# Modulated transformer block with rotary masked attention and squared-ReLU feed-forward

A Trainium2 kernel in Tile, and a series of changes to it. Each change is traced through the code, then its result is given.

The `Stream` object `S` keeps one queue of `[128, 2048]` loads, which `nc.sync` brings into `raw` tiles. ScalarE copies each half of a weight tile to an F32R tile, `wh` unless the load is kept in a `g4` or `g4b` tile, VectorE subtracts that copy to give the remainder `wl`, and TensorE adds three products of high and low parts. Modulation loads stand in the same queue and are used up by their own `step`. The first phase is written in the order that `first_order()` computes; after it, each `S.main()` call serves the next pair of halves by count. All PSUM tiles share the eight slots of the tag `bank`, and Tile derives the semaphores from the reads and writes of the tiles.

## The inputs

The reference program's inputs, by name, type and shape:

~~~text
x: float32 [1, 256, 2048]
c: float32 [1, 2048]
positions: int32 [1, 256]
attn_w_qkv: float32 [1, 2048, 3072]
attn_b_qkv: float32 [1, 3072]
attn_sink: float32 [1, 32]
attn_w_o: float32 [1, 2048, 2048]
attn_b_o: float32 [1, 2048]
mlstm_w_in: float32 [0, 2048, 6160]
mlstm_b_in: float32 [0, 6160]
mlstm_norm_w: float32 [0, 2048]
mlstm_w_o: float32 [0, 2048, 2048]
mlstm_b_o: float32 [0, 2048]
mod_w: float32 [1, 2048, 12288]
mod_b: float32 [1, 12288]
mlp_w1: float32 [1, 2048, 8192]
mlp_b1: float32 [1, 8192]
mlp_w2: float32 [1, 8192, 2048]
mlp_b2: float32 [1, 2048]
ln_mix_g: float32 [1, 2048]
ln_mix_b: float32 [1, 2048]
ln_mlp_g: float32 [1, 2048]
ln_mlp_b: float32 [1, 2048]
~~~

## The kernel

This version passes the check below. Parts that the changes do not touch are left out, as marked.

~~~python
import math
from contextlib import ExitStack
import numpy as np
import concourse.bass as bass
import concourse.tile as tile
from concourse import mybir
from concourse._compat import with_exitstack
from concourse.masks import make_identity
F32 = mybir.dt.float32
F32R = mybir.dt.float32r
I32 = mybir.dt.int32
AF = mybir.ActivationFunctionType
OP = mybir.AluOpType
AX = mybir.AxisListType
PSUM = bass.MemoryType.PSUM
D = 2048
S = 256
NT = S // 128
NK = D // 128
QKV = 3072
FF = 8192
DH = 64
NH = 32
ALPHA = 2.0 ** 0.25
LN_EPS = 1e-5
NEG = -1.0e30
BLK = 4
PRE = 2
OUT_AT = 5
X_AT = 11
SLOT_FILL = (1, 1, 1, 1, 1, 1, 1, 2, 2, 2, 2, 2, 2, 2, 2, 2, 2, 2, 2, 2, 1, 0, 0)
MIXG = (1,) * 16
MIXP = tuple(int(k < 4 or k % 2) for k in range(16))
FFG = (4, 4, 4, 4)
FFP = (2, 2, 4, 0)
GMP = 1
CORD = [4, 0, 5, 1, 2, 3]
UNITS = [(k, p) for k in range(NK) for p in range(3)]
RAWS = 5
MORE = 3
NHIGH = 5
NLOW = 5
VECS = 2
def mod_chunks():
    out = []
    for which, sizes, prods in (("m", MIXG, MIXP), ("f", FFG, FFP)):
        k0 = 0
        for nk, p in zip(sizes, prods):
            out += [("w" + which, p, k0, i) for i in range(2 * p)]
            out += [("c" + which, n, k, 0) for k in range(k0 + p, k0 + nk) for n in range(2)]
            k0 += nk
    for which, p in (("m", GMP), ("f", 0)):
        out += [("rg" + which, h, i, 0) for h in range(p) for i in range(8)]
        out += [("cg" + which, 0, k, 0) for k in range(8 * p, NK)]
    return {c: i for i, c in enumerate(out)}
MODS = mod_chunks()
SEQ = [(0, [1, 2]), (1, [3]), (2, []), ((0, 3), [4]), ((0, 4), [5]), (3, [6]), (4, [7]), (5, []),
       ((1, 3), [8]), ((1, 4), [9]), (6, [10]), (7, [11]), (8, [12]), ((2, 3), [13]),
       (9, [14]), (10, [15]), (11, [])]
XK = {0: 2, 2: 2, 4: 4, 8: 4, 12: 4}
def first_loads():
    out = [("m", 0, 0), ("m", 0, 1)]
    for n, ks in SEQ:
        out.append(("w", n))
        out += [("m", k, i) for k in ks for i in range(2)]
    return out
def first_order():
    cost = dict(gP=1.1, gD=2.37, r=.27, c=.3, a=.16, H=.55, T=.42, S=.42, h=1.0, l=1.18, u=1.37, e=.6, sp=.85, cp=.6)
    ops = {}
    def op(key, eng, after, rank, kind=None):
        ops[key] = eng, cost[kind or key[0]], after, rank
    for k in range(NK):
        g0, g1 = ("g", k, 0), ("g", k, 1)
        if MIXP[k]:
            op(g0, "PE", [("m", k, 0)], 0, "gP")
            op(g1, "PE", [("m", k, 1), g0], 0, "gP")
            op(("r", k), "ACT", [g1], 0)
            op(("c", k), "PE", [("r", k)], 0)
            op(("a", k), "DVE", [("c", k)], 0)
        else:
            for i, g in enumerate((g0, g1)):
                op(g, "DVE", [("m", k, i), ("cp", 3)], 2, "gD")
            op(("a", k), "DVE", [g0, g1], 0)
        op(("H", k), "ACT", [("a", k)], 0)
        op(("T", k), "DVE", [("a", k)], 1)
        op(("S", k), "DVE", [("H", k), ("T", k)], 0)
    halves, last, freed = [], {"e": [("cp", 3)]}, []
    for n, _ in SEQ:
        q = type(n) is tuple
        for x in range(2):
            h, l = ("h", n, x), ("l", n, x)
            op(h, "ACT", [("w", n)] + [("h",) + v for v in halves[-1:]], 1)
            op(l, "DVE", [h] + [("l",) + v for v in halves[-1:]], 1)
            if len(halves) >= NHIGH:
                ops[h][2].append(freed[len(halves) - NHIGH])
            if len(halves) >= NLOW:
                ops[l][2].append(freed[len(halves) - NLOW])
            halves.append((n, x))
            freed.append(("u", n, 2 + x if q else 2 * x + 1))
        for i in range(4):
            ks = range(4 * n[0], 4 * n[0] + 4) if q else [UNITS[4 * n + i][0]]
            after = [("l", n, i % 2 if q else i // 2)] + [("S", k) for k in ks] + last.get(q, [])
            if q and i % 2 == 0:
                after += last.get("e", [])
            op(("u", n, i), "PE", after, 3)
            last[q] = [("u", n, i)]
            if q and i % 2:
                op(("e", n, i // 2), "DVE" if n[0] else "ACT", [("u", n, i)], 1)
                last["e"] = [("e", n, i // 2)]
    for i in range(4):
        op(("sp", i), "PE", [("cp", i - 1)] if i else [("u", SEQ[0][0], 1)], 4)
        op(("cp", i), "ACT", [("sp", i)], 0)
    loads = first_loads()
    frees = {("g",) + v[1:] if v[0] == "m" else ("l", v[1], 1) for v in loads}
    land, done, engine, slots, out, at = {}, {}, dict(PE=0.0, ACT=0.0, DVE=0.0), [0.0] * (RAWS + MORE), [], 4.6
    ranks = {k: i for i, k in enumerate(ops)}
    while ops:
        while len(land) < len(loads) and slots:
            v = loads[len(land)]
            d = 2.47 * (1 + XK.get(v[1], 0) / 4 * (v[0] == "m" and v[2] == 0 and v[1] > 0))
            at = max(at, slots.pop(0) + 2.6) + d
            land[v] = at + .1
        best = None
        for key, (eng, d, after, rank) in ops.items():
            t = engine[eng]
            for x in after:
                if x in done:
                    e, end = done[x]
                    t = max(t, end + (0 if e == eng else .35 if e == "PE" else .15))
                elif x in land:
                    t = max(t, land[x])
                else:
                    break
            else:
                if best is None or (round(t, 2), rank, ranks[key]) < best[0]:
                    best = (round(t, 2), rank, ranks[key]), key, t
        _, key, t = best
# ... lines 138 to 144 left out
ORDER_ONLY = mybir.DependencyInfo(mybir.DependencyClass.NoSync, mybir.DependencyReason.DATA)
@with_exitstack
def hybrid_kernel(ctx: ExitStack, tc: tile.TileContext, a, out: bass.AP):
    nc = tc.nc
    cst = ctx.enter_context(tc.tile_pool(name="cst", bufs=1))
    sml = ctx.enter_context(tc.tile_pool(name="sml", bufs=4))
    raws = ctx.enter_context(tc.tile_pool(name="raws", bufs=RAWS))
    whp = ctx.enter_context(tc.tile_pool(name="whp", bufs=NHIGH))
    wlp = ctx.enter_context(tc.tile_pool(name="wlp", bufs=NLOW))
    gen = ctx.enter_context(tc.tile_pool(name="gen", bufs=20))
    psum = ctx.enter_context(tc.tile_pool(name="psum", bufs=8, space=PSUM))
    def bank(name="pa"):
        return psum.tile([128, 512], F32, name=name, tag="bank")
    dram = ctx.enter_context(tc.tile_pool(name="dram", bufs=1, space=bass.MemoryType.DRAM))
    early = ExitStack()
    ctx.push(early.__exit__)
    raws2 = early.enter_context(tc.tile_pool(name="raws2", bufs=MORE))
    more = []
    def g4b(dt=F32):
        if not more:
            early.close()
            more.append(ctx.enter_context(tc.tile_pool(name="gen2", bufs=2 * MORE)))
        return more[0].tile([128, 1024], dt, tag="g4b", name="g4b")
    def g4(dt=F32):
        return gen.tile([128, 1024], dt, tag="g4", name="g4")
    def f32(x):
        return x.bitcast(F32)
    cT = cst.tile([128, NK], F32, name="cT")
    nc.sync.dma_start(cT, a["cT"])
    pack = cst.tile([128, 274], F32, name="pack")
# ... lines 175 to 179 left out
    ident = cst.tile([128, 128], F32, name="ident")
# ... lines 181 to 184 left out
    eps = cst.tile([128, 1], F32, name="eps")
    nc.vector.memset(eps, LN_EPS)
    both = cst.tile([128, 2], F32, name="both")
# ... lines 188 to 191 left out
    nsnk = cst.tile([128, NH], F32, name="nsnk")
    nc.vector.tensor_scalar_mul(nsnk, snk, -1.0)
    cact = cst.tile([128, NK], F32, name="cact")
# ... lines 195 to 197 left out
    def masks():
        msk = cst.tile([128, NT, NT * 128], F32, name="msk")
        nc.gpsimd.memset(msk, 0.0)
        nc.gpsimd.affine_select(out=msk[:, 0, 128:], in_=msk[:, 0, 128:], compare_op=OP.is_ge, fill=NEG, base=0,
                                pattern=[[-1, 128]], channel_multiplier=1)
        nc.gpsimd.affine_select(out=msk[:, 1, :128], in_=msk[:, 1, :128], compare_op=OP.is_ge, fill=NEG, base=0,
                                pattern=[[1, 128]], channel_multiplier=-1)
        return msk
    trig = cst.tile([128, 2, 3, NT, 32], F32, name="trig")
    def rotary_tables():
        tmp = g4()
        posf = cst.tile([128, NT], F32, name="posf")
# ... lines 210 to 235 left out
    def bias_rows(src, n):
# ... lines 237 to 245 left out
        def split():
            nc.vector.tensor_copy(hl, raw[:, :512])
            nc.vector.tensor_sub(hl[32:32 + m], raw[32:32 + m, :512], f32(hl[32:32 + m]))
            nc.scalar.copy(sel, one)
        def add(ps, c):
            nc.tensor.matmul(ps, sel[:, c * 128:c * 128 + 128], hl, start=False, stop=True)
        return split, add
    def bias_all(src, b):
        for h in range(2):
            nc.gpsimd.dma_start(b[h], src[:, h * 1024:h * 1024 + 1024].partition_broadcast(128))
        return lambda c: b[c // 2][:, (c % 2) * 512:(c % 2) * 512 + 512]
    cb = cst.tile([128, D], F32, name="cb")
    class Stream:
        def __init__(self):
# ... lines 260 to 270 left out
            self.side = {}
        def plan(self, src, use=None, kept=0):
            self.q.append((src, use, kept))
        def loads(self):
            while len(self.raw) < len(self.q) and self.free:
                if len(self.raw) in self.side:
                    self.side.pop(len(self.raw))()
                self.home.append(self.free.pop(0))
                r = self.home[-1].tile([128, 2048], F32, name="raw")
                nc.sync.dma_start(r, self.q[len(self.raw)][0])
                self.raw.append(r)
        def freed(self, n):
            if self.deep or self.home[n] is raws:
                self.free.append(self.home[n])
        def pinned(self, i):
            if self.pin:
                tc.keep_in_program_order(i)
        def low(self):
            n = len(self.ls)
            r, kept = self.src[n]
            l = (g4, g4b)[kept - 1](F32R) if kept else wlp.tile([128, 1024], F32R, name="wl")
            self.pinned(nc.vector.tensor_sub(l, r, f32(self.hs[n])))
            self.ls.append(l)
            if n % 2:
                self.freed(self.of[n])
        def pump(self, vecs, must=0):
            while len(self.ls) < must or self.at < len(self.q):
# ... lines 298 to 316 left out
                h = (g4, g4b)[kept - 1](F32R) if kept else whp.tile([128, 1024], F32R, name="wh")
# ... lines 318 to 323 left out
        def half(self, at):
            n = len(self.hs)
            h = whp.tile([128, 1024], F32R, name="wh")
            s = self.raw[at][:, n % 2 * 1024:n % 2 * 1024 + 1024]
            self.pinned(nc.scalar.copy(h, s))
            self.hs.append(h)
            self.src.append((s, 0))
            self.of.append(at)
        def take(self, at):
            self.q[at][1](self.raw[at])
            self.freed(at)
        def passed(self, loads, chunks):
            self.at, self.im, self.used = loads, chunks, 2 * chunks
        def main(self):
            i = self.im
            self.pump(self.pace, 2 * i + 2)
            self.im += 1
            return self.halves(i)
        def halves(self, i):
            h, l = self.hs[2 * i:2 * i + 2], self.ls[2 * i:2 * i + 2]
            def at(x):
                return lambda k, n=512: x[k * n // 1024][:, k * n % 1024:k * n % 1024 + n]
            return at(h), at(l)
        def done(self, go=True):
            self.used += 1
            if go:
                self.pump(self.pace)
        def vecs(self, n):
            for _ in range(n):
                self.loads()
                if self.q[self.at][1] is None:
                    break
                self.q[self.at][1](self.raw[self.at])
                self.at += 1
                self.freed(self.at - 1)
            self.loads()
    S = Stream()
    class Mod:
        def __init__(self, chunks, width):
            self.chunks = chunks
            self.pairs = width == 64
            self.w = 128 if self.pairs else width
            self.kc = 2048 // (4 * width)
            self.n = len(chunks)
            self.i = 0
            self.first = True
            self.at = None
        def plan(self, i):
            S.plan(a["mod"][self.chunks[i]], self.step)
        def quad(self, lhsT, rhs, stop):
            w = self.w
            for j in range(4):
                i = nc.tensor.matmul(self.ps[32 * j:32 * j + 32, :w], lhsT[j] if type(lhsT) is list else lhsT,
                                     rhs[j], start=self.first, stop=stop)
                if j == 0:
                    S.pinned(i)
                    if S.behind and S.prev is not None:
                        tc.add_manual_dep(i.ins, S.prev.name, ORDER_ONLY, reason="behind")
            self.first = False
# ... lines 383 to 400 left out
        def out(self):
            self.r = sml.tile([128, 256], F32, name="mrow", bufs=1)
            S.pinned(nc.scalar.copy(self.r[:, :self.w], self.ps[:, :self.w]))
    class Col:
        def __init__(self, chunk, dst):
            self.chunk, self.dst = chunk, dst
        def plan(self, i):
            S.plan(a["mod"][self.chunk], self.step)
        def step(self, raw):
            S.pinned(nc.vector.tensor_tensor_reduce(out=raw, in0=raw, in1=cb, scale=1.0, scalar=0.0,
                                                    op0=OP.mult, op1=OP.add, accum_out=self.dst))
    class Group:
        def __init__(self, which, k0, nk, p, mb, dst):
            self.k0, self.nk, self.p, self.mb, self.dst = k0, nk, p, mb, dst
            self.m = Mod([MODS["w" + which, p, k0, i] for i in range(2 * p)], 64 * p) if p else None
            rows = [(self.m, i) for i in range(2 * p)]
            cols = [(Col(MODS["c" + which, n, k, 0], dst[:, n, k:k + 1]), 0)
                    for k in range(k0 + p, k0 + nk) for n in range(2)]
            self.set(rows, cols)
        def set(self, rows, cols):
            self.todo = []
            while rows or cols:
                if rows:
                    self.todo.append(rows.pop(0))
                if cols:
                    self.todo.append(cols.pop(0))
            self.n, self.planned = len(self.todo), 0
        def plan(self, n=1):
            for _ in range(n):
                if self.planned < self.n:
                    m, i = self.todo[self.planned]
                    m.plan(i)
                    self.planned += 1
        def columns(self):
# ... lines 435 to 448 left out
            else:
# ... lines 450 to 452 left out
                for n in range(2):
                    d, b = (u[:, n, k0:k0 + 4].rearrange("p (j h) -> p j h", j=2) for u in (self.dst, self.mb))
                    nc.vector.tensor_tensor(d, v[:, 2 * n:2 * n + 2], b, op=OP.add)
                return
            nc.vector.tensor_tensor(self.dst[:, :, k0:k0 + p], v, self.mb[:, :, k0:k0 + p], op=OP.add)
        def turned(self):
            self.pt = self.m.ps[:, 128:130]
            S.pinned(nc.tensor.matmul(self.pt, self.m.r[:, :128], both, start=True, stop=True))
        def added(self):
            k = slice(self.k0, self.k0 + 1)
            d, b = self.dst[:, :, k], self.mb[:, :, k]
            v = self.pt.rearrange("p (n k) -> p n k", n=2) if self.p else d
            S.pinned(nc.vector.tensor_tensor(d, v, b, op=OP.add))
    class Gate(Group):
        def __init__(self, which, p, gb):
            self.row = dram.tile([1, D], F32, name="row" + which)
# ... lines 469 to 475 left out
            self.col = cst.tile([128, NK], F32, name="col" + which)
# ... lines 477 to 479 left out
        def rows(self, m, h):
            pt = bank("pt")
            r = sml.tile([128, 256], F32, name="mrow", bufs=1)
            nc.scalar.copy(r, m.ps[:, :256])
            for x in range(2):
                nc.tensor.transpose(pt[:, x * 128:x * 128 + 128], r[:, x * 128:x * 128 + 128], ident)
            v = pt[:, :256].rearrange("p (x j q) -> p j x q", x=2, j=4)[:, :, :, 0]
            d = self.col[:, 8 * h:8 * h + 8].rearrange("p (j x) -> p j x", j=4)
            b = self.gb[:, 8 * h:8 * h + 8].rearrange("p (j x) -> p j x", j=4)
            nc.vector.tensor_tensor(d, v, b, op=OP.add)
        def spread(self, g):
            d, b = self.col[:, 8 * self.p:], self.gb[:, 8 * self.p:]
            nc.vector.tensor_tensor(d, d, b, op=OP.add)
            pt = bank("pt")
            nc.tensor.matmul(pt[:NK, :128], self.col, ident, start=True, stop=True)
            r = sml.tile([NK, 128], F32, name="grow", bufs=1)
            nc.scalar.copy(r, pt[:NK, :128])
            nc.gpsimd.dma_start(self.row.rearrange("o (k n) -> (o k) n", k=NK), r)
            for h in range(2):
                nc.gpsimd.dma_start(g[h], self.row[:, h * 1024:h * 1024 + 1024].partition_broadcast(128))
            return lambda c: g[c // 2][:, (c % 2) * 512:(c % 2) * 512 + 512]
    def groups(which, sizes, prods, mb, dst):
        out, k0 = [], 0
        for nk, p in zip(sizes, prods):
            out.append(Group(which, k0, nk, p, mb, dst))
            k0 += nk
        return out
    modm = cst.tile([128, 2, NK], F32, name="modm")
    modf = cst.tile([128, 2, NK], F32, name="modf")
    m_mix = groups("m", MIXG, MIXP, modmb, modm)
    m_ff = groups("f", FFG, FFP, modfb, modf)
    m_gm = Gate("m", GMP, gateb[:, 0])
    m_gf = Gate("f", 0, gateb[:, 1])
    LATE = [(3, 3), (2, 4), (3, 4)] + [(g, 5) for g in range(4)]
    wq = lambda g, p: S.plan(a["wqkv"][12 + (p - 3) * 4 + g])
    FIRST = first_loads()
    for v in FIRST:
        if v[0] == "m":
            if v[1] in XK and v[1] and v[2] == 0:
                S.side[len(S.q)] = lambda k=v[1]: load_x(k)
            m_mix[v[1]].plan()
        elif type(v[1]) is tuple:
            wq(*v[1])
        else:
            S.plan(a["wqkv"][v[1]])
    late = [m_gm, m_ff[0], m_ff[1], m_ff[2]]
    lp = [0]
    def plan_late(n):
        for _ in range(n):
            while lp[0] < len(late) and late[lp[0]].planned == late[lp[0]].n:
                lp[0] += 1
            if lp[0] < len(late):
                late[lp[0]].plan()
    OUTS = [(c, j) for j in range(4) for c in range(4)]
    for n in range(-PRE, OUT_AT + 16):
        plan_late(SLOT_FILL[n + PRE])
        if n == X_AT:
            S.side[len(S.q)] = lambda: load_rows()
        if n + PRE < len(LATE):
            wq(*LATE[n + PRE])
        elif n >= OUT_AT:
            S.plan(a["wo"][OUTS[n - OUT_AT]])
    S.stop = len(S.q)
    plan_late(4)
    W1_FILL = [1, 1, 1, 0, 0, 2, 0, 3, 0, 0, 0, 0, 0, 0, 0, 0]
    W1A = [(kg, fq) for p in ((0, 1), (2, 3)) for q in ((0, 1), (2, 3)) for kg in p for fq in q]
    for n, (kg, fq) in enumerate(W1A):
        left = [m.n - m.planned for m in m_ff]
        for _ in range(max(W1_FILL[n], left[2] if n == 6 else 0, left[2] + left[3] if n == 8 else 0)):
            m_ff[2 if m_ff[2].planned < m_ff[2].n else 3].plan()
        S.plan(a["w1a"][kg, fq])
    NF = FF // 128 // BLK
    for blk in range(BLK):
        for f in range(NF):
            if blk:
                if blk == 1 and f % 2:
                    if f == 1:
                        first_gf = len(S.q)
                    m_gf.plan()
                S.plan(a["w1b"][(blk - 1) * NF + f])
        for c in range(4):
            for kg in range(4):
                if blk == 1 and kg % 2:
                    m_gf.plan()
                S.plan(a["w2"][blk, c, kg], None, max(kg - 1, 0) if blk == BLK - 1 and c == 3 else 0)
    acc, xts, held, xs = {}, {}, {}, []
    def part(tiles, t, c):
        return tiles[c][:, t * 512:t * 512 + 512]
    def mm3(ps, xh, xl, wh, wl, start, stop):
        S.pinned(nc.tensor.matmul(ps, xh, wh, start=start, stop=False))
        nc.tensor.matmul(ps, xh, wl, start=False, stop=False)
        S.prev = nc.tensor.matmul(ps, xl, wh, start=False, stop=stop).ins
    def load_x(k0):
        nk = XK[k0]
        xt = g4()
        (nc.sync if k0 else nc.scalar).dma_start(xt[:, :nk * 256].rearrange("p (k t) -> p k t", k=nk),
                                                 a["xT"][:, k0:k0 + nk])
        for k in range(nk):
            xts[k0 + k] = xt[:, k * 256:k * 256 + 256]
    def load_rows():
        for c in range(4):
            xs.append(g4())
            nc.sync.dma_start(xs[c].rearrange("p (t n) -> p t n", t=NT), a["x"][:, :, c * 512:c * 512 + 512])
    def part_of(k, x):
        if k // 4 not in held:
            held[k // 4] = g4(F32R), g4(F32R)
        return held[k // 4][x][:, k % 4 * 256:k % 4 * 256 + 256]
    def modulated(x, k):
        sc, sh = modm[:, 0, k:k + 1], modm[:, 1, k:k + 1]
        if x == "H":
            S.pinned(nc.scalar.activation(part_of(k, 0), xts[k], AF.Identity, scale=sc, bias=sh))
        elif x == "T":
            full[k] = sml.tile([128, 512], F32, name="xm", tag="t2", bufs=3)[:, :256]
            S.pinned(nc.vector.tensor_scalar(full[k], xts[k], sc, sh, op0=OP.mult, op1=OP.add))
        else:
            S.pinned(nc.vector.tensor_sub(part_of(k, 1), full.pop(k), f32(part_of(k, 0))))
            xts.pop(k)
    full = {}
    half = {}
    def evict(c, pss):
        new = c not in acc
        if new:
            acc[c] = (g4b if late_tiles else g4)()
        for t in range(NT):
            bq(pss[t], c)
            add_part(pss[t], t, c, new)
    def banks():
        return [bank() for _ in range(NT)]
    sums = [banks() for _ in range(3)]
    gv = bank("gv")
    for k, m in enumerate(m_mix):
        if m.m is not None:
            m.m.at = lambda k=k: gv[:, k // 2 % 2 * 256:k // 2 % 2 * 256 + 256]
    def unit(wh, wl, n, i):
        k, p = UNITS[4 * n + i]
        hh, hl = held[k // 4]
        for t in range(NT):
            s = slice(k % 4 * 256 + t * 128, k % 4 * 256 + t * 128 + 128)
            mm3(sums[p][t], hh[:, s], hl[:, s], wh(i), wl(i), k == 0, False)
        if k == NK - 1:
            evict(CORD[p], sums[p])
    quarter_of = {}
    def quarter(wh, wl, g, p, i):
        hh, hl = held[g]
        t = i // 2
        if i % 2 == 0:
            quarter_of[g, p, t] = bank()
        for k in (i % 2 * 2, i % 2 * 2 + 1):
            s = slice(k * 256 + t * 128, k * 256 + t * 128 + 128)
            mm3(quarter_of[g, p, t], hh[:, s], hl[:, s], wh(k), wl(k), k == 0, k == 3)
    def spread(c):
        if c == 0:
            spread_to.append(bank())
        ps = spread_to[0]
        for k in range(4):
            kt = 4 * c + k
            i = nc.tensor.matmul(ps[:, k * 128:k * 128 + 128], cact[:, kt:kt + 1].to_broadcast([128, 128]), ident,
                                 start=True, stop=True)
            if k == 0:
                S.pinned(i)
    spread_to = []
    late_tiles = []
    def add_part(ps, t, c, new):
        d = acc[c][:, t * 512:t * 512 + 512]
        if new:
            S.pinned(nc.scalar.copy(d, ps))
        else:
            S.pinned(nc.vector.tensor_add(d, d, ps))
    BEGIN = [(3, 3), (2, 4), (0, 5)]
    def qkv(g, p):
        hh, hl = held[g]
        wh, wl = S.main()
        c = CORD[p]
        pss = half.pop(c, None) or banks()
        for k2 in (0, 2):
            for t in range(NT):
                for k in (k2, k2 + 1):
                    s = slice(k * 256 + t * 128, k * 256 + t * 128 + 128)
                    mm3(pss[t], hh[:, s], hl[:, s], wh(k), wl(k), k == 0 and (g, p) in BEGIN, False)
            S.done()
            if k2 == 0:
                yield
        if g < 3:
            half[c] = pss
        else:
            evict(c, pss)
    def run(gen, mid=()):
        next(gen)
        for f in mid:
            f()
        for _ in gen:
            pass
    def idle(n):
        ps = bank()
        for _ in range(n):
            tc.keep_in_program_order(nc.tensor.matmul(
                ps, onesr, onesr[:, None, :].to_broadcast([128, 4, 128]), start=True, stop=True))
# ... lines 677 to 686 left out
    for op, *v in first_order():
        if op == "g":
            k, i = v
            S.take(load_of["m", k, i])
            if k == 0:
                idle((5, 2)[i])
        elif op == "r":
            m_mix[v[0]].m.out()
        elif op == "c":
            m_mix[v[0]].turned()
            if v[0] == 0:
                idle(4)
        elif op == "a":
            m_mix[v[0]].added()
        elif op in "HTS":
            modulated(op, v[0])
            if op == "S" and v[0] == 1:
                split_bias()
        elif op == "h":
            S.half(load_of["w", v[0]])
        elif op == "l":
            S.low()
        elif op == "u":
            n, i = v
            w = S.halves(nth[n])
            if type(n) is tuple:
                quarter(*w, *n, i)
            else:
                unit(*w, n, i)
        elif op == "e":
            (g, p), t = v
            if g == 0 and t == 0:
# ... lines 719 to 728 left out
    def rope(c, which):
        A, B = acc[c], (g4b if late_tiles else g4)()
        Av = A.rearrange("p (t h d) -> p t h d", t=NT, h=8)
        Bv = B.rearrange("p (t h d) -> p t h d", t=NT, h=8)
        def tab(n):
            return trig[:, which, n, :, None, :].to_broadcast([128, NT, 8, 32])
# ... lines 735 to 743 left out
    def whole(gen):
        for A in gen:
            pass
        return A
    def heads_T(A):
        out = g4()
        for pr in range(2):
            pt = bank("pt")
            for i in range(2):
                for t in range(NT):
                    c = t * 512 + (pr * 2 + i) * 128
                    nc.tensor.transpose(pt[:, i * 256 + t * 128:i * 256 + t * 128 + 128], A[:, c:c + 128], ident)
            nc.scalar.copy(out[:, pr * 512:pr * 512 + 512], pt)
        return out
    qA, qT, PS, PP, PT, oT, ys = {}, {}, {}, {}, {}, {}, {}
    def scores(n):
# ... lines 760 to 768 left out
        P = g4()
        nm = sml.tile([128, 4], F32, name="nm")
# ... lines 771 to 777 left out
        es = sml.tile([128, 4], F32, name="es")
        nc.vector.tensor_add(es, nm, snk[:, hs])
        sm = sml.tile([128, 4], F32, name="sm")
# ... lines 781 to 787 left out
    def normalise(n):
        P, sm, es = PS.pop(n)
        rs = sml.tile([128, 4], F32, name="rs")
        nc.vector.tensor_add(rs, sm, es)
        if n == 15:
            warm = sml.tile([128, 4], F32, name="warm")
# ... lines 794 to 799 left out
    def probs_T(n):
        P = PP.pop(n)
        pT = g4()
        for kt in range(NT):
            pt = bank("pt")
            for r in range(4):
                nc.tensor.transpose(pt[:, r * 128:r * 128 + 128],
                                    P[:, r * 256 + kt * 128:r * 256 + kt * 128 + 128], ident)
            nc.scalar.copy(pT[:, kt * 512:kt * 512 + 512], pt)
        PT[n] = pT
    def values(n):
        j, t = n // 4, n // 2 % 2
        if t == 0:
            oT[j] = g4(F32R), g4(F32R)
        oh, ol = (z[:, t * 512:t * 512 + 512] for z in oT[j])
        po = bank()
        for rp in range(2):
            for kt in range(NT):
                for s in range(2):
                    c = kt * 512 + (2 * j + s) * 64
                    nc.tensor.matmul(po[64 * s:64 * s + 64, rp * 256:rp * 256 + 256], acc[5][:, c:c + 64],
                                     PT[n - 1 + rp][:, kt * 512 + s * 256:kt * 512 + s * 256 + 256],
                                     start=kt == 0 and rp == 0, stop=kt == 1 and rp == 1)
        nc.scalar.copy(oh, po)
        return lambda: nc.vector.tensor_sub(ol, po, f32(oh))
    def add_gated(ps, t, c, gt, stats):
        tmp = sml.tile([128, 512], F32, name="tmp", tag="t2", bufs=3)
        z = part(xs, t, c)
        nc.vector.tensor_tensor(tmp, ps, gt(c), op=OP.mult)
        nc.vector.tensor_add(z, z, tmp)
        nc.vector.bn_stats(stats[t][:, c], z)
    def norm_scalars(st):
        mv = sml.tile([128, 2], F32, name="mv")
        nc.vector.bn_aggr(mv, st)
        ve = sml.tile([128, 1], F32, name="ve")
        nc.vector.tensor_scalar_add(ve, mv[:, 1:2], LN_EPS)
        sd = sml.tile([128, 1], F32, name="sd")
        nc.scalar.activation(sd, ve, AF.Sqrt)
        r0 = sml.tile([128, 1], F32, name="r0")
        nc.vector.reciprocal(r0, sd)
        q = sml.tile([128, 1], F32, name="qq")
        nc.vector.scalar_tensor_tensor(q, r0, ve, r0, op0=OP.mult, op1=OP.mult)
        nc.vector.tensor_scalar(q, q, -0.5, 1.5, op0=OP.mult, op1=OP.add)
        nc.vector.tensor_mul(r0, r0, q)
        return mv, r0
    sc = []
    def normed(c, t):
        mv, rstd = sc[t]
        z = part(xs, t, c)
        if t and c == 0:
            nm = sml.tile([128, 1], F32, name="nmr")
            nc.vector.scalar_tensor_tensor(nm, mv[:, 0:1], -1.0, rstd, op0=OP.mult, op1=OP.mult)
            sc.append(nm)
        if t:
            tc.keep_in_program_order(nc.scalar.activation(z, z, AF.Identity, scale=rstd, bias=sc[2]))
        else:
            tc.keep_in_program_order(nc.vector.tensor_scalar(z, z, mv[:, 0:1], rstd, op0=OP.subtract, op1=OP.mult))
    def project(c, j):
        pss = [bank() for _ in range(NT)]
        last = j == 3 and c == 3
        wh, wl = S.main()
        oh, ol = oT[j]
        def step(t, rs):
            for r in rs:
                s = slice(t * 512 + r * 128, t * 512 + r * 128 + 128)
                mm3(pss[t], oh[:, s], ol[:, s], wh(r), wl(r), r == 0, r == 3)
        if last:
            for t in range(NT):
                step(t, range(4))
                if t == 0:
                    yield
                else:
                    S.done(False)
                    S.done(False)
                    S.stop, S.behind, S.pin = 0, False, True
                    S.nh = S.nl = 2
                    S.pump(4, 2 * S.im + 2)
                    S.nh, S.nl, S.pin = NHIGH, NLOW, False
                add_gated(pss[t], t, c, g1, st)
                sc.append(norm_scalars(st[t]))
                normed(0, t)
            return
        for r in (0, 2):
            for t in range(NT):
                step(t, (r, r + 1))
            S.done()
            if r == 0:
                yield
        for t, ps in enumerate(pss):
            if j == 0 and t == 0:
                ys[c] = g4b()
            y = part(ys, t, c)
            if j == 0:
                nc.vector.tensor_add(y, ps, bo(c))
            elif j < 3:
                nc.vector.tensor_add(y, y, ps)
            else:
                add_gated(ps, t, c, g1, st)
        if j == 2:
            project_0(c)
    def project_0(c):
        for t in range(NT):
            y, z = part(ys, t, c), part(xs, t, c)
            nc.vector.tensor_mul(y, y, g1(c))
            nc.vector.scalar_tensor_tensor(z, z, ALPHA, y, op0=OP.mult, op1=OP.add)
    a2 = cst.tile([128, NK], F32, name="a2")
    b2 = cst.tile([128, NK], F32, name="b2")
    def ff_columns(g):
        m_ff[g].columns()
        s = slice(4 * g, 4 * g + 4)
        scf, shf = modf[:, 0], modf[:, 1]
        nc.vector.tensor_mul(a2[:, s], lnT[:, 0, s], scf[:, s])
        nc.vector.tensor_mul(b2[:, s], lnT[:, 1, s], scf[:, s])
        nc.vector.tensor_add(b2[:, s], b2[:, s], shf[:, s])
    S.nh, S.nl = NHIGH, NLOW
    kA = whole(rope(4, 0))
    run(qkv(*LATE[0]))
    qA[0] = whole(rope(0, 1))
    kT = []
    run(qkv(*LATE[1]), [lambda: kT.append(heads_T(kA))])
    kT = kT[0]
    qT[0] = heads_T(qA[0])
    def mids(n):
        out = []
        if 0 < n <= 16:
            out.append(lambda: probs_T(n - 1))
        if n < 16:
            out.append(lambda: normalise(n))
        return out
    todo = []
    S.behind = True
    for n in range(OUT_AT + 16):
# ... lines 932 to 940 left out
        w = iter(())
        if n + PRE < len(LATE):
            w = qkv(*LATE[n + PRE])
        elif n >= OUT_AT:
            if n == OUT_AT:
                bo = bias_all(a["bo"], [g4b(), g4b()])
# ... lines 947 to 949 left out
            if i == 2:
                turn = rope(j + 1, 1)
                mid += [lambda: next(turn), lambda: next(turn)]
            if i == 3:
                mid.append(lambda: qA.__setitem__(j + 1, next(turn)))
                mid.append(lambda: qT.__setitem__(j + 1, heads_T(qA[j + 1])))
        next(w, None)
        for f in mid:
            f()
        next(w, None)
        if 0 < n <= 16 and n % 2 == 0:
            todo.append(values(n - 1))
        if n == 11:
            g1 = m_gm.spread([g4(), g4()])
            st = [sml.tile([128, 4, 6], F32, name=f"st{t}", bufs=2) for t in range(NT)]
        if n == 17:
            ff_columns(0)
    def ff_input(g):
        both, hf = [g4(F32R), g4(F32R)], g4()
        for kp in range(2):
            pt = bank("pt")
            for i in range(2):
                k = 4 * g + 2 * kp + i
                for t in range(NT):
                    nc.tensor.transpose(pt[:, i * 256 + t * 128:i * 256 + t * 128 + 128],
                                        part(xs, t, k // 4)[:, (k % 4) * 128:(k % 4) * 128 + 128], ident)
            for i in range(2):
                k = 4 * g + 2 * kp + i
                s = slice((2 * kp + i) * 256, (2 * kp + i) * 256 + 256)
                hh, hl = (both[kp][:, i * 512 + x * 256:i * 512 + x * 256 + 256] for x in range(2))
                nc.scalar.activation(hh, pt[:, i * 256:i * 256 + 256], AF.Identity,
                                     scale=a2[:, k:k + 1], bias=b2[:, k:k + 1])
                if i:
                    nc.scalar.activation(hf[:, s], pt[:, i * 256:i * 256 + 256], AF.Identity,
                                         scale=a2[:, k:k + 1], bias=b2[:, k:k + 1])
                else:
                    nc.vector.tensor_scalar(hf[:, s], pt[:, i * 256:i * 256 + 256], a2[:, k:k + 1],
                                            b2[:, k:k + 1], op0=OP.mult, op1=OP.add)
                nc.vector.tensor_sub(hl, hf[:, s], f32(hh))
        return both
    def ff_in(k):
        return h2[k // 4][k % 4 // 2][:, k % 2 * 512:k % 2 * 512 + 512]
    h2 = [ff_input(0)]
    for c in range(1, 4):
        for t in range(NT):
            normed(c, t)
    def square_split(ps, ft, n, u, at):
        rl = sml.tile([128, 512], F32, name="rl", tag="t2", bufs=3)
        e = n * 256
        for i in range(n):
            s = slice(i * 256, i * 256 + 256)
            nc.scalar.activation(rl[:, s], ps[:, s], AF.Relu, bias=b1[:, ft + i:ft + i + 1])
        uf = sml.tile([128, 512], F32, name="uf", tag="t2", bufs=3)
        nc.vector.tensor_mul(uf[:, :e], rl[:, :e], rl[:, :e])
        nc.scalar.copy(u[:, at:at + e], uf[:, :e])
        nc.vector.tensor_sub(u[:, 512 + at:512 + at + e], uf[:, :e], f32(u[:, at:at + e]))
    def square_halves(ps, ft, u, at):
        v = sml.tile([128, 512], F32, name="rl", tag="t2", bufs=3)
        nc.scalar.activation(v[:, 256:], ps[:, 256:], AF.Identity, bias=b1[:, ft:ft + 1])
        nc.vector.tensor_add(v[:, :256], v[:, 256:], ps[:, :256])
        uf = sml.tile([128, 512], F32, name="uf", tag="t2", bufs=3)[:, :256]
        nc.vector.scalar_tensor_tensor(uf, v[:, :256], 0.0, v[:, :256], op0=OP.max, op1=OP.mult)
        h, l = u[:, at:at + 256], u[:, 512 + at:512 + at + 256]
        nc.scalar.copy(h, uf)
        nc.vector.tensor_sub(l, uf, f32(h))
    g2 = None
    uacc = [g4() for _ in range(4)]
    us = []
    opened = {}
    for n, (kg, fq) in enumerate(W1A):
        if n in (1, 7, 9):
            ff_columns(len(h2))
            h2.append(ff_input(len(h2)))
        wh, wl = S.main()
        for fp in range(2):
            if kg % 2 == 0:
                opened[fq, fp] = bank()
            ps = opened[fq, fp]
            for fi in range(2):
                o = ps[:, fi * 256:fi * 256 + 256]
                for k in range(4):
                    w = (fp * 2 + fi) * 4 + k
                    hb = ff_in(4 * kg + k)
                    hh, hl = hb[:, :256], hb[:, 256:]
                    new, end = kg % 2 == 0 and fi + k == 0, kg % 2 == 1 and fi == 1 and k == 3
                    nc.tensor.matmul(o, wh(w, 128), hh, start=new, stop=False)
                    nc.tensor.matmul(o, wh(w, 128), hl, start=False, stop=False)
                    nc.tensor.matmul(o, wl(w, 128), hh, start=False, stop=end)
            S.done()
            av = uacc[fq][:, fp * 512:fp * 512 + 512]
            if kg == 1:
                nc.scalar.copy(av, ps)
            elif kg == 3:
                nc.vector.tensor_add(av, av, ps)
                u = g4(F32R)
                square_split(av, fq * 4 + fp * 2, 2, u, 0)
                us.append(u)
    def ff_hidden(blk):
        nonlocal g2
        us = []
        for f in range(NF):
            ft = blk * NF + f
            if f % 2 == 0:
                us.append(g4(F32R))
            wh, wl = S.main()
            ps = bank()
            for k in range(NK):
                hb = ff_in(k)
                nc.tensor.matmul(ps, wh(k, 128), hb, start=k == 0, stop=False)
                nc.tensor.matmul(ps[:, :256], wl(k, 128), hb[:, :256], start=False, stop=k == NK - 1)
                if k % 8 == 7:
                    S.done()
            square_halves(ps, ft, us[-1], (f % 2) * 256)
            if blk == 2 and f == 1:
                g2 = m_gf.spread([g4b(), g4b()])
        return us
    def ff_mm(ps, us, kg, t, w, start, stop, ks=range(4)):
        wh, wl = w
        for k in ks:
            n = 4 * kg + k
            s = slice((n % 2) * 256 + t * 128, (n % 2) * 256 + t * 128 + 128)
            u = us[n // 2]
            mm3(ps, u[:, :512][:, s], u[:, 512:][:, s], wh(k), wl(k), start and k == 0, stop and k == 3)
    def ff_out(blk, us, c):
        pss = [bank() for _ in range(NT)]
        for kg in range(4):
            w = S.main()
            for k2 in (0, 2):
                for t in range(NT):
                    ff_mm(pss[t], us, kg, t, w, kg == 0, kg == 3, (k2, k2 + 1))
                S.done()
        return pss
# ... lines 1082 to 1084 left out
    for blk in range(BLK - 1):
        if blk:
            us = ff_hidden(blk)
        for c in range(4):
            if blk == 1:
                gb = [sml.tile([128, 512], F32, name="gb", tag="t2", bufs=3) for _ in range(2)]
# ... lines 1091 to 1109 left out
    st = [sml.tile([128, 4, 6], F32, name=f"st{t}", bufs=2) for t in range(NT)]
    def base(c):
        for t in range(NT):
            y, z = part(ys, t, c), part(xs, t, c)
            nc.vector.tensor_mul(y, y, g2(c))
            nc.vector.tensor_add(z, z, y)
# ... lines 1116 to 1198 left out
def kernel(**inputs):
# ... lines 1200 to 1203 left out
    for name, v in _layout(inputs).items():
        arrays[f"in_{name}"] = v
        aps[name] = nc.dram_tensor(f"in_{name}", v.shape, mybir.dt.from_np(v.dtype), kind="ExternalInput").ap()
    out = nc.dram_tensor("out_0", (S, D), F32, kind="ExternalOutput").ap()
# ... lines 1208 to 1212 left out
~~~

## The check

Each version is built for the chip and then run in the instruction-level simulator with its race detector on. The run must end, and the outputs must be finite and agree with the reference within bounds. A version can fail by a data race (a PSUM bank conflict among them), a semaphore race, a deadlock, NaN or inf, wrong values, a read of memory that it has not written, or a refusal by the build. The simulator fills memory that was never written with NaN and refuses most reads of bytes that still belong to an earlier tile. Tile gives a tile its slot at its first write; tiles of one tag take their slots in the order in which the code first writes them, while other ready work may be reordered; a deadlock over slots is found when the kernel is built.

## Change 1, to the kernel above

~~~diff
--- before.py
+++ after.py
@@ -540,9 +540,10 @@
         elif n >= OUT_AT:
             S.plan(a["wo"][OUTS[n - OUT_AT]])
     S.stop = len(S.q)
+    W1_FILL = [1, 1, 1, 0, 1, 1, 1, 3, 0, 0, 0, 0, 0, 0, 0, 0]
+    W1A = [(kg, fq) for p in ((0, 1), (2, 3)) for q in ((0, 1), (2, 3)) for kg in p for fq in q]
+    S.plan(a["w1a"][W1A[0]])
     plan_late(4)
-    W1_FILL = [1, 1, 1, 0, 0, 2, 0, 3, 0, 0, 0, 0, 0, 0, 0, 0]
-    W1A = [(kg, fq) for p in ((0, 1), (2, 3)) for q in ((0, 1), (2, 3)) for kg in p for fq in q]
     for n, (kg, fq) in enumerate(W1A):
         left = [m.n - m.planned for m in m_ff]
         for _ in range(max(W1_FILL[n], left[2] if n == 6 else 0, left[2] + left[3] if n == 8 else 0)):
@@ -1017,8 +1018,9 @@
     us = []
     opened = {}
     for n, (kg, fq) in enumerate(W1A):
-        if n in (1, 7, 9):
-            ff_columns(len(h2))
+        if n in (1, 4, 9):
+            ff_columns((1, 4, 9).index(n) + 1)
+        if n in (1, 6, 9):
             h2.append(ff_input(len(h2)))
         wh, wl = S.main()
         for fp in range(2):
~~~

The change queues a `w1a` load for `W1A[0]` ahead of `plan_late(4)`, alters `W1_FILL`, and runs `ff_columns(2)` at `n == 4` and `ff_input(2)` at `n == 6`. Two things are to be checked: whether every `m_ff[2]` load has been stepped before `ff_columns(2)` reads its results, and whether the queued `w1a` loads match, one for one, the `(kg, fq)` that each `S.main()` serves.

`late` holds 16 + 8 + 8 + 8 = 40 loads. `SLOT_FILL` sums to 34 and `plan_late(4)` makes 38, so `m_ff[2]` lacks two. The first two entries of `W1_FILL` add them, the last one in front of the third `w1a` load in the queue. `S.main()` at `n == 2` needs that load split, so `ff_columns(2)` at `n == 4` reads finished sums.

The loop over `enumerate(W1A)` still starts at 0 and still ends in `S.plan(a["w1a"][kg, fq])`. With the added plan, `(0, 0)` is queued twice: seventeen loads for sixteen `S.main()` calls. `halves(i)` serves `self.hs[2 * i:2 * i + 2]`, by count alone.

At `n == 0` the weights fit. At `n == 1` the loop wants `(0, 1)` and gets the second `(0, 0)`; at `n == 2` it wants `(1, 0)` and gets `(0, 1)`. The first `S.main()` in `ff_out` receives `(3, 3)` instead of `w2[0, 0, 0]`. Every `raw` is `[128, 2048]`, so no shape objects, and the feed-forward sums use wrong weights.

Verdict: it gives wrong values.

Result: the version gave wrong values.

~~~text
output 0 (1, 256, 2048): relative error 1.155e+00 (under 2e-2 is asked for); farthest at (0, 206, 71): -44.844940185546875 for 31.141733169555664
~~~

## Change 2, to the kernel above

~~~diff
--- before.py
+++ after.py
@@ -541,7 +541,7 @@
             S.plan(a["wo"][OUTS[n - OUT_AT]])
     S.stop = len(S.q)
     plan_late(4)
-    W1_FILL = [1, 1, 1, 0, 0, 2, 0, 3, 0, 0, 0, 0, 0, 0, 0, 0]
+    W1_FILL = [1, 1, 1, 1, 1, 2, 1, 2, 0, 0, 0, 0, 0, 0, 0, 0]
     W1A = [(kg, fq) for p in ((0, 1), (2, 3)) for q in ((0, 1), (2, 3)) for kg in p for fq in q]
     for n, (kg, fq) in enumerate(W1A):
         left = [m.n - m.planned for m in m_ff]
~~~

The change redistributes the `m_ff` loads among the `w1a` loads through `W1_FILL` and leaves the consuming loop as it was. Two things are to be checked: whether all of `m_ff[2]` and `m_ff[3]` is planned and stepped before `ff_columns(2)` and `ff_columns(3)`, and whether `S.pump` can free each `raw` tile in the new order without a circular wait against the `wh` and `wl` slots.

Before the loop, `SLOT_FILL` (sum 34) and `plan_late(4)` have planned 38 of the 40 loads in `late`, so `m_ff[2]` lacks two and `m_ff[3]` all eight. The fills at `n` 0 and 1 complete `m_ff[2]`. The fills 1, 1, 1, 2, 1, 2 at `n` 2 to 7 are the eight of `m_ff[3]`, and `max` adds none at `n == 8`. `S.main()` pumps until `2 * i + 2` lows exist, so its call at `n == 1` passes the last `m_ff[2]` load and its call at `n == 7` the last of `m_ff[3]`. `ff_columns(2)` at 7 and `ff_columns(3)` at 9 come later.

The first three fills are unchanged, so only `m_ff[3]` loads move. `FFP[3]` is 0, so each is a `Col`, whose `step` is one `tensor_tensor_reduce` in place on `raw`. It takes no `wh`, `wl` or `bank` slot. At most two stand between weight loads, against five `raws` slots. A weight needs two of five `wh` and `wl` slots, released by matmuls that use only earlier loads. No wait closes on itself.

Verdict: it passes the check.

Result: the version passed the check.

## Change 3, to the kernel above

~~~diff
--- before.py
+++ after.py
@@ -27,12 +27,12 @@
 BLK = 4
 PRE = 2
 OUT_AT = 5
-X_AT = 11
-SLOT_FILL = (1, 1, 1, 1, 1, 1, 1, 2, 2, 2, 2, 2, 2, 2, 2, 2, 2, 2, 2, 2, 1, 0, 0)
+X_AT = 12
+SLOT_FILL = (1, 1, 2, 2, 2, 2, 3, 2, 1, 2, 2, 1, 2, 2, 1, 2, 2, 1, 2, 1, 0, 0, 0)
 MIXG = (1,) * 16
 MIXP = tuple(int(k < 4 or k % 2) for k in range(16))
 FFG = (4, 4, 4, 4)
-FFP = (2, 2, 4, 0)
+FFP = (0, 4, 4, 0)
 GMP = 1
 CORD = [4, 0, 5, 1, 2, 3]
 UNITS = [(k, p) for k in range(NK) for p in range(3)]
@@ -55,7 +55,7 @@
     return {c: i for i, c in enumerate(out)}
 MODS = mod_chunks()
 SEQ = [(0, [1, 2]), (1, [3]), (2, []), ((0, 3), [4]), ((0, 4), [5]), (3, [6]), (4, [7]), (5, []),
-       ((1, 3), [8]), ((1, 4), [9]), (6, [10]), (7, [11]), (8, [12]), ((2, 3), [13]),
+       ((1, 3), [8]), ((1, 4), [9]), (6, [10]), (7, [11]), (8, []), ((2, 3), [12]), ((2, 4), [13]),
        (9, [14]), (10, [15]), (11, [])]
 XK = {0: 2, 2: 2, 4: 4, 8: 4, 12: 4}
 def first_loads():
@@ -84,7 +84,7 @@
         op(("H", k), "ACT", [("a", k)], 0)
         op(("T", k), "DVE", [("a", k)], 1)
         op(("S", k), "DVE", [("H", k), ("T", k)], 0)
-    halves, last, freed = [], {"e": [("cp", 3)]}, []
+    halves, last, freed = [], {}, []
     for n, _ in SEQ:
         q = type(n) is tuple
         for x in range(2):
@@ -510,7 +510,7 @@
     m_ff = groups("f", FFG, FFP, modfb, modf)
     m_gm = Gate("m", GMP, gateb[:, 0])
     m_gf = Gate("f", 0, gateb[:, 1])
-    LATE = [(3, 3), (2, 4), (3, 4)] + [(g, 5) for g in range(4)]
+    LATE = [(3, 3), (3, 4)] + [(g, 5) for g in range(4)]
     wq = lambda g, p: S.plan(a["wqkv"][12 + (p - 3) * 4 + g])
     FIRST = first_loads()
     for v in FIRST:
@@ -522,7 +522,7 @@
             wq(*v[1])
         else:
             S.plan(a["wqkv"][v[1]])
-    late = [m_gm, m_ff[0], m_ff[1], m_ff[2]]
+    late = [m_gm] + m_ff[:3]
     lp = [0]
     def plan_late(n):
         for _ in range(n):
@@ -645,7 +645,6 @@
             S.pinned(nc.scalar.copy(d, ps))
         else:
             S.pinned(nc.vector.tensor_add(d, d, ps))
-    BEGIN = [(3, 3), (2, 4), (0, 5)]
     def qkv(g, p):
         hh, hl = held[g]
         wh, wl = S.main()
@@ -655,7 +654,7 @@
             for t in range(NT):
                 for k in (k2, k2 + 1):
                     s = slice(k * 256 + t * 128, k * 256 + t * 128 + 128)
-                    mm3(pss[t], hh[:, s], hl[:, s], wh(k), wl(k), k == 0 and (g, p) in BEGIN, False)
+                    mm3(pss[t], hh[:, s], hl[:, s], wh(k), wl(k), k == 0 and (g == 0 or p < 5), False)
             S.done()
             if k2 == 0:
                 yield
@@ -891,12 +890,13 @@
             y = part(ys, t, c)
             if j == 0:
                 nc.vector.tensor_add(y, ps, bo(c))
-            elif j < 3:
-                nc.vector.tensor_add(y, y, ps)
-            else:
-                add_gated(ps, t, c, g1, st)
-        if j == 2:
-            project_0(c)
+                continue
+            nc.vector.tensor_add(y, y, ps)
+            if j == 3:
+                z = part(xs, t, c)
+                nc.vector.tensor_mul(y, y, g1(c))
+                nc.vector.scalar_tensor_tensor(z, z, ALPHA, y, op0=OP.mult, op1=OP.add)
+                nc.vector.bn_stats(st[t][:, c], z)
     def project_0(c):
         for t in range(NT):
             y, z = part(ys, t, c), part(xs, t, c)
@@ -959,9 +959,11 @@
         next(w, None)
         if 0 < n <= 16 and n % 2 == 0:
             todo.append(values(n - 1))
-        if n == 11:
+        if n == 13:
             g1 = m_gm.spread([g4(), g4()])
             st = [sml.tile([128, 4, 6], F32, name=f"st{t}", bufs=2) for t in range(NT)]
+        if n == 18:
+            project_0(3)
         if n == 17:
             ff_columns(0)
     def ff_input(g):
~~~

The change moves unit `(2, 4)` into `SEQ`, drops the initial `last["e"]` dependency, retunes `FFP` and `SLOT_FILL`, and applies `g1` later. Two things are to be checked: whether `first_order()` still places every `quarter` after `("cp", 3)` so the eight `bank` slots suffice, and whether each `xs[c]` gets `ALPHA` and the whole gated sum exactly once before its `bn_stats`.

`first_order()` picks by `(round(t, 2), rank, ranks[key])`, with rank 3 for `u` and 4 for `sp`. With `last` empty, the first quarter of `(0, 3)` waits only for its `l` and for `S` 0 to 3. Each `sp` after the first waits for the `cp` before it and loses ties to ready units. By the printed costs `sp` 2 gets PE at about 38.2, in the gap before `S` 3 ends. Units `("u", 2, 1)` to `("u", 2, 3)` then hold PE until about 43.2. There `sp` 3 and the quarter tie on time, and rank lists the quarter first.

`spread_to[0]` is live from `sp` 0 to `cp` 3. With six banks in `sums` and `gv`, eight of eight are held. The quarter needs a ninth. Its first matmul and that of `spread(3)` both go through `S.pinned`. The quarter waits for `cp` 3, `cp` 3 for `sp` 3, and `sp` 3 stands behind the quarter on TensorE: a deadlock.

The second place holds: `c` 0 to 2 apply `ALPHA` once at `j == 3`, and `c` 3 in `project_0(3)`, before `add_gated`.

Verdict: it deadlocks.

Result: the version deadlocked.

~~~text
DeadlockException: Deadlock detected!
Tile pa_524 (needed by I-525, InstMatmult from kernel.py::569) is waiting for a slot of tag 'bank' of pool 'psum' (bufs=8); all of that tag's slots are held by gv_125, pa_119, pa_120, pa_121, pa_122, pa_123, pa_124, pa_378.
Tile raw_559 (needed by I-560, InstDMACopy from kernel.py::280) is waiting for a slot of tag 'raw' (without tag= or offset=, a tile's tag is its name) of pool 'raws2' (bufs=3); all of that tag's slots are held by raw_352, raw_376, raw_422.
Tile raw_577 (needed by I-578, InstDMACopy from kernel.py::280) is waiting for a slot of tag 'raw' (without tag= or offset=, a tile's tag is its name) of pool 'raws' (bufs=5); all of that tag's slots are held by raw_311, raw_418, raw_447, raw_483, raw_503.
[cut]
~~~
